# A change to a kernel

A Trainium2 kernel in Tile. Each change is traced through the code before it is run; then its result is given, and at the end why.

## The inputs

From the reference program:

~~~python
D_MODEL = 1024
BATCH = 1
SEQ = 2048
DEPTH = 1
CHUNK = 64
N_META = 16
D_CONV = D_MODEL // 2
N_SB_HEADS = 8
SB_HEAD_DIM = 64
D_SB = N_SB_HEADS * SB_HEAD_DIM
D_MIX = D_CONV + D_SB
CONV_WIDTH = 31
Q_BLOCK = 128
D_IN_PROJ = 3 * D_CONV + 4 * D_SB
RMS_EPS = 1e-6
LN_EPS = 1e-5
kernel_name = "hymba_conformer_stickbreaking_trunk"
_drawn_inputs = setup_inputs
def setup_inputs(seed: int = 0) -> dict:
    key = jax.random.key(seed)
    ks = jax.random.split(key, 12)
    f32 = jnp.float32
    nrm = lambda k, shape, s: jax.random.normal(k, shape, f32) * s
    return {
        "x": nrm(ks[0], (BATCH, SEQ, D_MODEL), 1.0),
        "meta_tokens": nrm(ks[1], (N_META, D_MODEL), 1.0),
        "pre_norm_g": 1.0 + nrm(ks[2], (DEPTH, D_MODEL), 0.02),
        "post_norm_g": 1.0 + nrm(ks[3], (DEPTH, D_MODEL), 0.02),
        "w_in": nrm(ks[4], (DEPTH, D_MODEL, D_IN_PROJ), D_MODEL ** -0.5),
        "conv_w": nrm(ks[5], (DEPTH, CONV_WIDTH, D_CONV), CONV_WIDTH ** -0.5),
        "conv_b": nrm(ks[6], (DEPTH, D_CONV), 0.02),
        "conv_ln_g": 1.0 + nrm(ks[7], (DEPTH, D_CONV), 0.02),
        "conv_ln_b": nrm(ks[8], (DEPTH, D_CONV), 0.02),
        "w_pw2": nrm(ks[9], (DEPTH, D_CONV, D_CONV), D_CONV ** -0.5),
        "b_pw2": nrm(ks[10], (DEPTH, D_CONV), 0.02),
        "w_out": nrm(ks[11], (DEPTH, D_MIX, D_MODEL), D_MIX ** -0.5),
    }
def setup_inputs(seed=0):
    import zlib
    import numpy as np
    out = dict(_drawn_inputs(seed))
    spreads = {}
    factors = {'post_norm_g': 4.248,
     'conv_b': 3.023,
     'conv_ln_g': 4.783,
     'conv_ln_b': 5.923,
     'b_pw2': 3.341}
    for name, (base, spread) in spreads.items():
        noise = np.random.default_rng([zlib.crc32(name.encode()), seed]).standard_normal(out[name].shape)
        drawn = base * np.exp(spread * noise) if base else spread * noise
        out[name] = __import__('jax').numpy.asarray(drawn.astype(out[name].dtype))
    for name, factor in factors.items():
        out[name] = (out[name] * factor).astype(out[name].dtype)
    return out
~~~

## The kernel

This version passes the check below. Parts that the changes do not touch are left out, as marked.

~~~python
from collections import deque
from contextlib import ExitStack
import numpy as np
import concourse.bass as bass
import concourse.tile as tile
from concourse import mybir
from concourse._compat import with_exitstack
from concourse.masks import make_identity
F32 = mybir.dt.float32
F32R = mybir.dt.float32r
BF16 = mybir.dt.bfloat16
AF = mybir.ActivationFunctionType
ALU = mybir.AluOpType
PSUM = bass.MemoryType.PSUM
DRAM = bass.MemoryType.DRAM
P = 128
D = 1024
KD = D // P
SEQ = 2048
NM = 16
TC = 512
NCH = SEQ // TC
NTB = TC // P
CC = 512
NJ = CC // P
NH = 8
HD = 64
CW = 31
HIST = CW - 1
NPROJ = 3584
OC = 256
MS = NM + 1
SCALE = HD ** -0.5
EV, WB, RAWS, PR, EHL = 6, 4, 2, 9, 4
APART = (), (), (2, 3), (1, 2, 3)
LAGS, LEAD = 1.5, 0.2
TAP, APART_TAP = 0.67, 1.25
EARLY = 6
LAG = 3
WINDOW = 10.0
BANKS = {"mm": 2, "T": 4, "av": 1, "cv": 1}
G_A, G_B, G_CG, G_Q, G_K, G_V, G_SG = (4 * i for i in range(7))
def slab_keys():
    for g in range(NPROJ // P):
        for k in range(0, KD, 4):
            yield "w_in", g * P, P, k
    for j in range(NJ):
        yield "w_pw2", j * P, P, 0
    for n in range(0, D, OC):
        for k in range(0, KD, 2):
            yield "w_out", n, OC, k
SHARES = (35.0, 190.0), (77.0, 225.0), (118.0, 225.0), (160.0, 125.0)
def extent(ap):
    return ap.offset, ap.offset + sum((n - 1) * abs(d) for d, n in list(ap.ap)[1:])
class Clock:
    def __init__(self):
        self.ready, self.used, self.free, self.rings = {}, {}, {}, {}
        self.dma = 0.0
        self.soon = []
    def writers(self, ap, before=None):
        return [e for e in self.soon if e.touches(e.outs, ap) and (not before or e.n < before)]
    def readers(self, ap):
        return [e for e in self.soon if e.touches(e.ins, ap)]
    def at(self, ap, before=None):
        late = self.writers(ap, before)
        if late:
            return max(e.at() for e in late) + 1.5
        parts = self.ready.get(ap.name)
        if not parts:
            return 0.0
        lo, hi = extent(ap)
        hit = [t for o, t in parts.items() if lo <= o <= hi]
        return max(hit or parts.values())
    def take(self, tag, bufs, name):
        ring = self.rings.setdefault(tag, deque())
        if len(ring) == bufs:
            self.free[name] = self.used.get(ring.popleft(), 0.0)
        ring.append(name)
    def oldest(self, tag, bufs):
        ring = self.rings.get(tag, ())
        return ring[0] if len(ring) == bufs else None
    def next_free(self, tag, bufs):
        return self.used.get(self.oldest(tag, bufs), 0.0)
class Later:
    count = 0
    def __init__(self, clock, what, ins, outs, engine, date, bank):
        self.clock, self.what, self.ins, self.outs = clock, what, ins, outs
        self.engine, self.date, self.bank = engine, date, bank
        Later.count += 1
        self.n = Later.count
        self.names = {getattr(a, "name", a) for a in (*ins, *outs)}
    @staticmethod
    def touches(mine, ap):
        for m in mine:
            if isinstance(m, str) or isinstance(ap, str):
                if m == ap:
                    return True
            elif m.name == ap.name:
                (a, b), (c, d) = extent(m), extent(ap)
                if a <= d and c <= b:
                    return True
        return False
    def at(self):
        t = max([self.date] + [self.clock.at(a, self.n) for a in self.ins])
        if self.bank:
            t = max(t, self.clock.next_free(self.bank, BANKS[self.bank]))
        return t
class Engine:
    def __init__(self, clock, engine, cost, wait, run):
        self.clock, self.engine, self.cost, self.wait, self.run = clock, engine, cost, wait, run
        self.now = self.work = 0.0
        self.gap = None
    def __getattr__(self, name):
        call = getattr(self.engine, name)
        def issue(out, *args, **kw):
            c = self.clock
            outs = [out] + [kw[k] for k in ("accum_out",) if k in kw]
            ins = [a for a in (*args, *kw.values()) if hasattr(a, "ap")]
            for a in (*ins, *outs):
                for e in c.writers(a):
                    self.run(e)
            for a in outs:
                for e in c.readers(a):
                    self.run(e)
            near = [a for a in ins if a.space != DRAM]
            when = max([c.at(a) for a in near] + [c.free.get(out.name, 0.0)]) + self.wait
            if self.gap:
                self.gap(when)
            n = max(int(np.prod(a.shape[1:])) for a in (out, *args) if hasattr(a, "shape"))
            busy, late = self.cost(name, n, kw)
            start = max(self.now, when)
            self.now = start + busy
            self.work += busy
            done = self.now + late
            if name == "dma_start":
                size = 4 * int(np.prod(out.shape))
                c.dma = max(c.dma, start + 1.6) + size / 370e3
                done = c.dma + 0.7
            for a in outs:
                c.ready.setdefault(a.name, {})[a.offset] = done
            for a in (*outs, *near):
                c.used[a.name] = max(c.used.get(a.name, 0.0), done)
            return call(out, *args, **kw)
        return issue
def pe_cost(name, n, kw):
    return max(4.5e-3 + n * 4.41e-4, 0.108 if n >= 64 else 0.06), 0.19
def dve_cost(name, n, kw):
    if "scan" in name:
        return 0.06 + 2.21e-3 * n, 0.085
    return (0.06 if name == "tensor_tensor" else 0.125) + 1.055e-3 * n, 0.085
def act_cost(name, n, kw):
    extra = sum(hasattr(kw.get(k), "ap") for k in ("scale", "bias")) * 0.08
    return 0.07 + 8.33e-4 * n + extra + (0.15 if "accum_out" in kw else 0.0), 0.1
def pool_cost(name, n, kw):
    if "dma" in name:
        return 0.575, 0.0
    if name == "tensor_tensor":
        return (0.52 if n <= 8 else 0.05 + 2.34e-3 * n), 0.06
    return 0.12 + 9e-4 * n, 0.06
def sp_cost(name, n, kw):
    return 0.42, 0.0
class Stream:
    def __init__(self, pieces, engine):
        self.pieces, self.engine, self.done = pieces, engine, 0.0
        self.need = next(pieces, None)
    def at(self):
        return self.need() if self.need else float("inf")
    def go(self):
        before = self.engine.work
        self.need = next(self.pieces, None)
        self.done += self.engine.work - before
@with_exitstack
def trunk(ctx: ExitStack, tc: tile.TileContext, x, meta, cpack, post_g, wpack, out):
    nc = tc.nc
    w_in, w_pw2, w_out = "w_in", "w_pw2", "w_out"
    clock = Clock()
    soon = clock.soon
    def run(e):
        if e in soon:
            soon.remove(e)
            e.what()
    def force(mark):
        for e in clock.writers(mark):
            run(e)
    def when(what, ins, outs=(), engine=None, date=0.0, tag=None):
        soon.append(Later(clock, what, ins, outs, engine, date, tag))
    pe = Engine(clock, nc.tensor, pe_cost, 0.15, run)
    dve = Engine(clock, nc.vector, dve_cost, 0.04, run)
    act = Engine(clock, nc.scalar, act_cost, 0.04, run)
    pool = Engine(clock, nc.gpsimd, pool_cost, 0.04, run)
    sp = Engine(clock, nc.sync, sp_cost, 0.0, run)
    def in_us(t, what, ins=(), outs=()):
        when(what, ins, outs, date=pe.now + t)
    slab_at = {key: wpack[i] for i, key in enumerate(slab_keys())}
    const = ctx.enter_context(tc.tile_pool(name="const", bufs=1))
    sb = ctx.enter_context(tc.tile_pool(name="sb", bufs=1))
    ps = ctx.enter_context(tc.tile_pool(name="ps", bufs=1, space=PSUM))
    dr = ctx.enter_context(tc.tile_pool(name="dr", bufs=1, space=DRAM))
    hold = set()
    def room(tag, bufs):
        old = clock.oldest(tag, bufs)
        assert old not in hold, old
        while True:
            late = [e for e in soon if old in e.names]
            if not late:
                return
            run(late[0])
    def T(tag, shape, bufs, dt=F32):
        room(tag, bufs)
        t = sb.tile(shape, dt, tag=tag, name=tag, bufs=bufs)
        clock.take(tag, bufs, t.name)
        return t
    def PT(tag, shape):
        bufs = BANKS[tag]
        room(tag, bufs)
        t = ps.tile(shape, F32, tag=tag, name=tag, bufs=bufs)
        clock.take(tag, bufs, t.name)
        return t
    def need(*aps, tag=None, given=None):
        def at():
            if given and not given():
                return 1e6
            t = max([clock.at(a) for a in aps] + [0.0])
            if tag:
                t = max(t, clock.next_free(tag, BANKS[tag]))
            return t + 0.1
        return at
    ident = const.tile([P, P], F32, name="ident")
    make_identity(nc, ident)
    cp = const.tile([P, NJ * CW + KD + 4 * NJ], F32, name="cp")
    cw = cp[:, 0 : NJ * CW].rearrange("p (j w) -> p j w", w=CW)
    o = NJ * CW
    preg = cp[:, o : o + KD]
    o += KD
    convb = cp[:, o : o + NJ]
    lng = cp[:, o + NJ : o + 2 * NJ]
    lnb = cp[:, o + 2 * NJ : o + 3 * NJ]
    bpw = cp[:, o + 3 * NJ : o + 4 * NJ]
    nhalf = const.tile([P, 1], F32, name="nhalf")
    nc.gpsimd.memset(nhalf, -0.5)
    tri = const.tile([P, TC], F32, name="tri")
    nc.gpsimd.memset(tri, 0.0)
    one = nc.gpsimd.to_reg(1.0)
    nc.gpsimd.affine_select(
        tri[:, TC - P :], tri[:, TC - P :], pattern=[[-1, P]], compare_op=ALU.is_gt, fill=one,
        base=0, channel_multiplier=1,
    )
    vcol = [const.tile([P, NJ, NTB], F32, name=f"vcol{i}") for i in range(2)]
    zcol = const.tile([P, 1], F32, name="zcol")
    nc.gpsimd.memset(zcol, 0.0)
    vm = const.tile([P, 2, NJ, P], F32R, name="vm")
    km = const.tile([P, 2, NJ, 2 * NM], F32R, name="km")
    zt = const.tile([P, TC], F32, name="zt")
    cm = const.tile([P, NTB, NH, MS], F32, name="cm")
    sgm = const.tile([P, NTB, NH, MS], F32, name="sgm")
    ct = [const.tile([P, HIST + TC], F32, name=f"ct{j}") for j in range(NJ)]
    def clear():
        for j in range(NJ):
            nc.gpsimd.memset(ct[j][:, 0 : HIST - NM], 0.0)
        nc.gpsimd.memset(km.bitcast(F32), 0.0)
        nc.gpsimd.memset(vm.bitcast(F32), 0.0)
        nc.gpsimd.memset(cm, 0.0)
        nc.gpsimd.memset(sgm, 0.0)
    kscr = dr.tile([NH, 2, HD, NM + SEQ], F32, name="kscr")
    qscr = dr.tile([NJ, 2, P, NM + SEQ], F32, name="qscr")
    vscr = dr.tile([NJ, NM + SEQ, 2 * P], F32, name="vscr")
    sscr = dr.tile([NCH, NJ, P, TC], F32, name="sscr")
    gscr = dr.tile([NCH, NJ, P, TC], F32, name="gscr")
    u_now = []
    xs = {}
    taps, taps_apart = deque(), deque()
    def step():
        for e in list(soon):
            if e in soon and e.at() <= pe.now + LEAD and (
                e.engine is None or e.engine.now <= pe.now + LAGS
            ):
                run(e)
        while taps and dve.now + TAP <= pe.now + LAGS:
            tap()
        while taps_apart and pool.now + APART_TAP <= pe.now + LAGS:
            tap_apart()
    def tap():
        if next(taps[0], None) is None:
            taps.popleft()
    def tap_apart():
        if next(taps_apart[0], None) is None:
            taps_apart.popleft()
    def fill_gap(when):
        dve.gap = None
        while taps and dve.now + TAP <= when:
            tap()
        dve.gap = fill_gap
    dve.gap = fill_gap
    def rstd_of(acc, n, eps, rows=P, cols=1):
        v = T("st1", [P, cols], 5)
        pool.tensor_scalar(v[:rows], acc[:rows], 1.0 / n, eps, op0=ALU.mult, op1=ALU.add)
        r = T("st2", [P, cols], 6)
        pool.tensor_tensor(
            r[:rows], v[:rows], nhalf[:rows].to_broadcast([rows, cols]), op=ALU.pow
        )
        return r
    def ev():
        return T("ev", [P, 1 + NM + TC], EV)[:, : NM + TC]
    def sumsq(t, rows=P):
        junk = T("ev", [P, D], EV, BF16)
        acc = T("st0", [P, 1], 5)
        act.activation(junk[:rows], t, AF.Square, accum_out=acc[:rows])
        return acc
    def split(y, hi, lo, eng=pool, then=None):
        def high():
            act.activation(hi, y, AF.Copy)
            when(low, [hi, y], [lo])
        def low():
            eng.tensor_tensor(lo, y, hi.bitcast(F32), op=ALU.subtract)
            if then:
                then()
        when(high, [y], [hi, lo])
    def finish_off(pieces):
        while True:
            try:
                next(pieces)
            except StopIteration as e:
                return e.value
    def specs():
        def cols(g):
            for j in range(NJ):
                yield w_in, (g + j) * P, P, 0, KD
        def proj_specs(c):
            for j in range(NJ):
                yield w_in, (G_B + j) * P, P, 0, KD
                yield w_in, (G_A + j) * P, P, 0, KD
            yield from cols(G_K)
            yield from cols(G_V)
            yield from cols(G_Q)
        def out_specs(k0, k1):
            for n in range(0, D, OC):
                yield w_out, n, OC, k0, k1
        def chunk(c):
            yield from cols(G_SG)
            if c > 0:
                yield from out_specs(0, KD)
            yield from cols(G_CG)
            for j in range(NJ):
                yield w_pw2, j * P, P, 0, NJ
            yield from proj_specs(c + 1) if c + 1 < NCH else out_specs(0, KD - 1)
# ... lines 346 to 351 left out
    for turn, (w, n0, cols, ka, kb) in specs():
        for k0 in range(ka, kb, 4 * P // cols):
            left[w, n0, cols, k0] = left.get((w, n0, cols, k0), 0) + 1
    again = [key for key, n in left.items() if n > 1]
    wscr = dr.tile([len(again), P, 2, 4 * P], F32, name="wscr")
    place = {key: wscr[i] for i, key in enumerate(again)}
    order = []
    there = set()
    for turn, (w, n0, cols, ka, kb) in specs():
        step_k = 4 * P // cols
        for k0 in range(ka, kb, step_k):
            key = w, n0, cols, k0
            n = (min(k0 + step_k, kb) - k0) * cols
            kept, save = key in there, key not in there and key in place and turn > 0
            if save:
                there.add(key)
            order.append((key, n, kept, save))
    todo_w = deque(order)
    whole = [key for key, n, kept, save in order if not kept]
    at = {key: i for i, key in enumerate(slab_keys())}
    todo_raw = deque(zip(whole[::2], whole[1::2]))
    raws, ready, held, tags = deque(), deque(), [], deque()
    def load_raw():
        while todo_raw and len(raws) < RAWS:
            a, b = todo_raw.popleft()
            assert at[b] == at[a] + 1
            raw = T("wr", [P, 2, 4 * P], RAWS)
            sp.dma_start(raw, wpack[at[a] : at[a] + 2].rearrange("i p n -> p i n"))
            raws.append([raw, 0])
    def prepare(most=WB):
        while most and todo_w:
            if tags.count("w") < WB:
                tag, bufs = "w", WB
            elif not (raws or todo_raw) and tags.count("wr") < RAWS:
                tag, bufs = "wr", RAWS
            else:
                return
            tags.append(tag)
            most -= 1
            key, n, kept, save = todo_w.popleft()
            both = T(tag, [P, 2, 4 * P], bufs, F32R)[:, :, :n]
            if kept:
                sp.dma_start(both.bitcast(F32), place[key][:, :, :n])
            else:
                if not raws:
                    load_raw()
                raw, i = raws[0]
                def keep_it(key=key, both=both):
                    when(
                        lambda: pool.dma_start(place[key], both.bitcast(F32)), [both[:, 1]]
                    )
                split(raw[:, i], both[:, 0], both[:, 1], then=keep_it if save else None)
# ... lines 404 to 410 left out
    def release():
        held.pop()
        tags.popleft()
        prepare()
    def weights(w, n0, cols=P, ka=0, kb=KD):
        parts = []
        for k0 in range(ka, kb, 4 * P // cols):
            if not ready:
                prepare()
            key, both = ready.popleft()
            held.append(key)
            assert key == (w, n0, cols, k0)
            parts.append(both)
        return parts
    def mm3(w, mh, ml, nk, n, last=True, given=None):
        pt = None
        for k0 in range(0, nk, 2):
# ... lines 428 to 430 left out
            yield need(
                *(t for k in ks for t in (*w[k // 4], mh(k), ml(k))),
                tag=None if pt is not None else "mm",
            )
            if pt is None:
# ... lines 436 to 444 left out
    def segs(c, with_meta):
        if c == 0 and with_meta:
            h = (NM + TC) // 2
            return [(0, h), (h, h)]
        return [(NM, TC)]
    def new_u():
        u_now[:] = [T(n, [P, KD, NM + TC], 1, F32R) for n in ("uh", "ul")]
    def load_meta():
        m = T("q2", [P, D], 2)[:NM]
        sp.dma_start(m, meta)
        sp.dma_start(cp, cpack)
        return m
    def meta_norm(m):
        r = rstd_of(sumsq(m, NM), D, 1e-6, NM)
        dve.tensor_scalar(m, m, r[:NM], None, op0=ALU.mult)
    def meta_in(m):
# ... lines 461 to 469 left out
        hi = uh[:, :, 0:NM]
        act.activation(hi, t, AF.Copy)
        dve.tensor_tensor(ul[:, :, 0:NM], t, hi.bitcast(F32), op=ALU.subtract)
        keep["meta"] = True
    def tok():
        return T("tok", [P, 2, D], 2)
    def load_in(c, half):
        t = tok()
        for b in range(2):
            t0 = c * TC + (2 * half + b) * P
            sp.dma_start(t[:, b], x[t0 : t0 + P, :])
            xs[c, 2 * half + b] = t[:, b]
        for b in range(2):
            norm_in(c, 2 * half + b)
    def norm_in(c, tb):
        t = xs[c, tb]
        def measure():
            acc = sumsq(t)
            when(lambda: rate(acc), [acc])
        def rate(acc):
            r = rstd_of(acc, D, 1e-6)
            when(lambda: scale(r), [r, t], [t])
        def scale(r):
            dve.tensor_scalar(t, t, r, None, op0=ALU.mult)
            keep["scaled", c, tb] = True
        when(measure, [t])
    def turn_in(c):
# ... lines 497 to 502 left out
        for k in range(KD):
# ... lines 504 to 509 left out
            g = preg[:, k : k + 1]
            act.activation(uh[:, k, NM:], pt, AF.Copy, scale=g)
            dve.scalar_tensor_tensor(
                ul[:, k, NM:], pt, g, uh[:, k, NM:].bitcast(F32), op0=ALU.mult, op1=ALU.subtract
            )
            keep["turned", c] = k + 1
    def proj(c, g, evac, with_meta):
        yield need(given=lambda: ("turned", c) in keep and (c or "meta" in keep))
        w = weights(w_in, g * P)
        uh, ul = u_now
        for o, n in segs(c, with_meta):
            pt = yield from mm3(
                w, lambda k: uh[:, k, o : o + n], lambda k: ul[:, k, o : o + n], KD, n,
                o + n == NM + TC,
                (lambda k: k < keep["turned", c]) if keep["turned", c] < KD else None,
            )
            evac(pt, o, n)
    def qk_proj(c, g, scr, with_meta):
        for j in range(NJ):
            o0 = 0 if (with_meta and c == 0) else NM
            hilo = []
            def ev_qk(pt, o, n):
                if not hilo:
                    hilo.extend(T("ehl", [P, NM + TC], EHL, F32R) for _ in range(2))
                hi, lo = hilo
                act.activation(hi[:, o : o + n], pt, AF.Copy)
                dve.tensor_tensor(
                    lo[:, o : o + n], pt, hi[:, o : o + n].bitcast(F32), op=ALU.subtract
                )
            yield from proj(c, g + j, ev_qk, with_meta)
            hi, lo = hilo
            def store(j=j, hi=hi, lo=lo):
                cols = slice(c * TC + o0, (c + 1) * TC + NM)
                for i, t in ((0, hi), (1, lo)):
                    if g == G_Q:
                        sp.dma_start(scr[j, i, :, cols], t[:, o0:].bitcast(F32))
                        continue
                    for e in range(2):
                        sp.dma_start(
                            scr[2 * j + e, i, :, cols],
                            t[e * HD : (e + 1) * HD, o0:].bitcast(F32),
# ... lines 551 to 555 left out
            if g == G_Q:
                when(
                    lambda a=(j, hi, lo): meta_scores(*a), [hi, lo], [zt], tag="T",
                    date=pe.now + 1.0,
                )
    def meta_scores(j, hi, lo):
        pt = PT("T", [P, TC])
        zp = pt[: 2 * NM]
        pe.matmul(zp, km[:, 0, j, :], hi[:, NM:], start=True, stop=False)
        pe.matmul(zp, km[:, 0, j, :], lo[:, NM:], start=False, stop=False)
        pe.matmul(zp, km[:, 1, j, :], hi[:, NM:], start=False, stop=True)
        act.activation(zt[2 * j * NM : 2 * (j + 1) * NM], zp, AF.Copy)
    def in_proj(c):
        base = HIST - NM
        for j in range(NJ):
            sgb = []
            def ev_b(pt, o, n):
                if not sgb:
                    sgb.append(T("ehl", [P, NM + TC], EHL))
                act.activation(sgb[0][:, o : o + n], pt, AF.Sigmoid)
            def ev_a(pt, o, n):
                if c > 0:
                    dve.tensor_copy(ct[j][:, 0:HIST], ct[j][:, TC : TC + HIST])
                dve.tensor_tensor(
                    ct[j][:, base + o : base + o + n], pt, sgb[0][:, o : o + n], op=ALU.mult
                )
# ... lines 582 to 587 left out
        yield from qk_proj(c, G_K, kscr, True)
        yield from values(c)
        yield from qk_proj(c, G_Q, qscr, False)
    def values(c):
        for j in range(NJ):
            vts = []
            def ev_v(pt, o, n):
                if not vts:
                    vt = T("ev", [P, 1 + NM + TC], EV)
                    vts.append(vt)
                    if c == 0:
                        pool.memset(vt[:, 0:1], 0.0)
                    else:
                        pool.tensor_copy(
                            vt[:, NM : NM + 1], vcol[(c - 1) % 2][:, j, NTB - 1 :]
                        )
                act.activation(vts[0][:, 1 + o : 1 + o + n], pt, AF.Copy)
            yield from proj(c, G_V + j, ev_v, True)
            def differences(vt, j):
                o = 0 if c == 0 else NM
                dv = T("ev", [P, 1 + NM + TC], EV)[:, : NM + TC]
                pool.tensor_tensor(
                    dv[:, o:], vt[:, o : NM + TC], vt[:, o + 1 :], op=ALU.subtract
                )
                pool.tensor_copy(vcol[c % 2][:, j], vt[:, NM + P :: P])
                when(lambda: turn(dv, j, P, NM, NTB), [dv], ["v"], tag="T")
                if c == 0:
                    when(lambda: turn(dv, j, NM, 0, 1), [dv], ["v"], tag="T")
            def turn(dv, j, rows, t0, nb):
                pt = PT("T", [P, NTB, P])[:rows, :nb]
                for b in range(nb):
                    pe.transpose(pt[:, b], dv[:, t0 + b * rows : t0 + (b + 1) * rows], ident)
                for b in range(0, nb, 2):
                    n = min(2, nb - b)
                    part = T("mixs", [P, 2, 4, HD], 8, F32R)[:rows, 0:n]
                    hi, lo = part[:, :, 0::3, :], part[:, :, 1:3, :]
                    d = pt[:, b : b + n].rearrange("p b (h d) -> p b h d", d=HD)
                    act.activation(hi, d, AF.Copy)
                    dve.tensor_tensor(lo, d, hi.bitcast(F32), op=ALU.subtract)
                    row = c * TC + t0 + b * rows
                    when(
                        lambda row=row, n=n, part=part: sp.dma_start(
                            vscr[j, row : row + n * rows, :].rearrange(
                                "(b p) d -> p b d", p=rows
                            ),
                            part.rearrange("p b k d -> p b (k d)").bitcast(F32),
                        ),
                        [part], ["v"],
                    )
            when(lambda vt=vts[0], j=j: differences(vt, j), [vts[0]], [vcol[c % 2], "v"])
            if c == 0 and j == 0:
                in_us(4.5, meta_k, outs=[km])
    def meta_k():
        force("k")
        for e in range(2):
            rows = slice(e * HD, (e + 1) * HD)
            for i in range(2):
                sp.dma_start(
                    km[rows, i, :, e * NM : (e + 1) * NM].bitcast(F32),
                    kscr[e::2, i, :, 0:NM].rearrange("j d s -> d j s"),
                )
    def meta_v():
        force("v")
        for h in range(NH):
            e, j = h % 2, h // 2
            rows = slice(e * HD, (e + 1) * HD)
            for i in range(2):
                blk = (0 if i == 0 else 1) if e == 0 else (3 if i == 0 else 2)
                sp.dma_start(
                    vm[h * NM : (h + 1) * NM, i, j, rows].bitcast(F32),
                    vscr[j, 0:NM, blk * HD : (blk + 1) * HD],
                )
    def sb_gate(c):
        for j in range(NJ):
            def ev_g(pt, o, n):
                sg = ev()[:, :TC]
                act.activation(sg, pt, AF.Sigmoid)
                dve.tensor_tensor(sg, pt, sg, op=ALU.mult)
                when(lambda j=j: sp.dma_start(gscr[c, j], sg), [sg], ["g"])
            yield from proj(c, G_SG + j, ev_g, False)
    parts = []
# ... lines 669 to 682 left out
    def conv_apart(c, j):
        acc = T("acc", [P, TC], 4)
        def product(w):
            pd = T("pd", [P, TC], 2)
            act.activation(pd, ct[j][:, w : w + TC], AF.Copy, scale=cw[:, j, w : w + 1])
            return pd
        act.activation(
            acc, ct[j][:, 0:TC], AF.Identity, scale=cw[:, j, 0:1], bias=convb[:, j : j + 1]
        )
        pd = product(1)
        for w in range(1, CW):
            yield True
            this, pd = pd, w + 1 < CW and product(w + 1)
            pool.tensor_tensor(acc, acc, this, op=ALU.add)
        accs[c][j] = acc
    def conv_norm(c, accs, sw, xh):
        scaled = []
        def summed():
            if len(accs) == NJ:
                return pe.now
            return max(dve.now, pool.now, pe.now) + 2.0 if taps or taps_apart else 1e6
        yield summed
        while taps:
# ... lines 706 to 708 left out
        def scale(tb, mv):
            r = rstd_of(mv[:, 1:2], 1, 1e-5)
            def times():
                dve.tensor_scalar(xh[tb], xh[tb], r, None, op0=ALU.mult)
                scaled.append(tb)
            when(times, [xh[tb], r], [xh[tb]])
# ... lines 715 to 728 left out
        for j in range(NJ):
# ... lines 730 to 736 left out
            sg = ev()[:, :TC]
            act.activation(sg, pt, AF.Sigmoid, scale=g, bias=b)
            y = ev()[:, :TC]
            act.activation(y, pt, AF.Identity, scale=g, bias=b)
            hi = T("mixs", [P, TC], 8, F32R)
            lo = T("mixs", [P, TC], 8, F32R)
            def swish(y, sg, hi, lo):
                dve.tensor_tensor(y, y, sg, op=ALU.mult)
                split(y, hi, lo)
            when(lambda a=(y, sg, hi, lo): swish(*a), [y, sg], [hi, lo])
            sw.append((hi, lo))
    def conv_gate(c, gates):
        for j in range(NJ):
            def ev_g(pt, o, n):
                act.activation(gates[j], pt, AF.Sigmoid)
                dve.tensor_tensor(gates[j], pt, gates[j], op=ALU.mult)
            yield from proj(c, G_CG + j, ev_g, False)
        keep["gates", c] = True
# ... lines 755 to 768 left out
    def load_q(c, h):
        force("q")
        q2 = T("q2", [P, 2, TC], 2, F32R)
        rows = slice(h % 2 * HD, (h % 2 + 1) * HD)
        for half in range(2):
            sp.dma_start(
                q2[half * HD : (half + 1) * HD].bitcast(F32),
                qscr[h // 2, :, rows, NM + c * TC : NM + (c + 1) * TC].rearrange("i p s -> p i s"),
            )
        return dict(q2=q2, prev=[None] * NTB)
    def load_k(h, kc):
        force("k")
        s0 = NM + kc * TC
        kk = T("kk", [P, TC], 2, F32R)
        sp.dma_start(
            kk.bitcast(F32), kscr[h, :, :, s0 : s0 + TC].rearrange("l d s -> (l d) s")
        )
        return kk
    def load_first(c, force=False):
        if ("first", c) not in keep and (force or (("q", c) in keep and ("z", c - 1) in keep)):
            keep["first", c] = load_q(c, 0), load_k(0, c)
    def attention(c, mixs):
        heads = {}
        def load_v(h, kc):
            if kc == c:
                force("v")
            s0, e = NM + kc * TC, h % 2
            vk = T("vk", [P, NTB, P], 2, F32R)
            sp.dma_start(
                vk.bitcast(F32),
                vscr[h // 2, s0 : s0 + TC, e * P : (e + 1) * P].rearrange(
                    "(b p) d -> p b d", p=P
                ),
            )
            return vk
        def weigh(u, r):
# ... lines 805 to 807 left out
            wd = P * (r + 1) if diag else TC
            wz = max(wd, 256)
            z = PT("T", [P, TC])
            for i in range(2):
# ... lines 812 to 814 left out
                )
            act.activation(z[:, :wd], z[:, :wd], AF.Sigmoid, scale=-SCALE)
            pr = T("pr", [P, TC], PR)
            dve.tensor_tensor_scan(
                pr[:, :wd][:, ::-1], z[:, :wd][:, ::-1],
                tri[:, TC - wd :][:, ::-1] if diag else zcol.to_broadcast([P, TC]),
                1.0 if diag else prev[r][:, 0:1],
                op0=ALU.mult, op1=ALU.max,
            )
            prev[r] = pr
            u["a"].append(pr)
            if kc == 0:
                when(
                    lambda: pool.tensor_copy(cm[:, r, h, NM : NM + 1], pr[:, 0:1]), [pr], [cm]
                )
        def flip(u, b):
# ... lines 831 to 836 left out
            ah = T("ah", [P, TC], 3, F32R)
            act.activation(ah[:, r0 * P :], pt[:, r0 * P :], AF.Copy)
            al = T("al", [P, TC], 3, F32R)
            dve.tensor_tensor(
                al[:, r0 * P :], pt[:, r0 * P :], ah[:, r0 * P :].bitcast(F32), op=ALU.subtract
            )
            u["at"].append((ah, al))
        def gather(u, b):
            r0 = b if u["diag"] else 0
            ah, al = u["at"][b]
            if u["diag"] and b == 0:
                heads[u["h"]]["av"] = PT("av", [P, TC])
# ... lines 849 to 856 left out
        def needs_of(u, b):
            first = u["diag"] and b == 0
            late = c == NCH - 1 and u["h"] >= EARLY and u["kc"] == 0 and b == NTB - 1
            return need(
                *u["at"][b], u["vk"], tag="av" if first else None,
                given=(lambda: "s" in keep) if late else None,
            )
        def finish(h):
# ... lines 865 to 867 left out
            if c == NCH - 1 and h >= EARLY:
                tmp = keep["s"]
                act.activation(tmp[m : m + HD], av[l : l + HD], AF.Copy)
                dve.tensor_tensor(
                    tmp[m : m + HD], av[m : m + HD], tmp[m : m + HD], op=ALU.add
                )
            else:
                tmp, oth = (T("ev", [P, 1 + NM + TC], EV)[m : m + HD, :TC] for _ in range(2))
                act.activation(tmp, av[l : l + HD], AF.Copy)
                act.activation(oth, av[m : m + HD], AF.Copy)
                def total():
                    pool.tensor_tensor(tmp, tmp, oth, op=ALU.add)
                    pool.dma_start(sscr[c, h // 2, m : m + HD], tmp)
                    keep["total", c, h] = True
                when(total, [tmp, oth], [tmp, "s"])
# ... lines 883 to 890 left out
        for i in range(len(order) + 1):
            u = None
            if i < len(order):
                h, kc = order[i]
                u = dict(h=h, kc=kc, diag=kc == c, kk=kk, a=[], at=[])
                if i + 1 < len(order):
                    if order[i + 1][0] != h:
                        heads[h + 1] = load_q(c, h + 1)
                    kk = load_k(*order[i + 1])
            for b in range(NTB if u else len(flips)):
                if b == 1 and not u and c == NCH - 1:
                    fin = meta_keys(c, EARLY, NH, mixs)
                    next(fin)
                if done and (b == 1 or not u and b == 0):
                    done["vk"] = load_v(done["h"], done["kc"])
                if u:
                    yield need(heads[u["h"]]["q2"], u["kk"], tag="T")
                    weigh(u, b)
                if len(pend) >= LAG:
                    yield needs_of(*pend[0])
                    gather(*pend.pop(0))
                if flips and (b or not u or flips[0][0] is not done):
                    f = flips.popleft()
                    yield need(*f[0]["a"], tag="T")
# ... lines 915 to 921 left out
            if i == 1:
# ... lines 923 to 929 left out
                dve.tensor_copy(sgm[:, :, :, 0:NM], pt)
                pool.memset(sgm[:, :, :, NM:], 0.0)
                if c == 0:
                    in_us(15.0, meta_v, outs=[vm])
# ... lines 934 to 939 left out
    def meta_keys(c, h0, h1, mixs):
# ... lines 941 to 948 left out
        bm = ev()[:, :TC].rearrange("p (b h s) -> p b h s", b=NTB, h=NH)
        hold.add(bm.name)
        if part:
            pool.memset(bm, 0.0)
        zm = sgm[:, :, hs, 0:NM]
        act.activation(zm, zm, AF.Sigmoid, scale=-SCALE)
        for r in range(NTB):
            fl = lambda t: t[:, r, hs].rearrange("p h s -> p (h s)")[:, ::-1]
            dve.tensor_tensor_scan(
                fl(sgm), fl(sgm), fl(cm), 0.0, op0=ALU.mult, op1=ALU.max
            )
        when(lambda: pool.tensor_copy(bm[:, :, hs], zm), [sgm], [bm])
        given = {}
        force("s")
        force("g")
        def bring(j):
            sp.dma_start(given[j][1], sscr[c, j])
            sp.dma_start(given[j][0], gscr[c, j])
            when(lambda: rest(j), [given[j][1], vcol[c % 2]], [given[j][1]])
        def rest(j):
            sr = given[j][1]
            s4 = sr.rearrange("p (b t) -> p b t", t=P)
            pool.tensor_tensor(
                s4, s4, vcol[c % 2][:, j].unsqueeze(2).to_broadcast([P, NTB, P]), op=ALU.add
            )
        def fetch(j):
            given[j] = [ev()[:, :TC] for _ in range(2)]
            hold.update(t.name for t in given[j])
            bring(j)
        js = range(h0 // 2, h1 // 2)
        if not part:
            both = [tok().rearrange("p j (i t) -> p j i t", i=2) for _ in range(2)]
            for j in js:
                given[j] = [both[j // 2][:, j % 2, i] for i in range(2)]
                in_us(0.8 * j, lambda j=j: bring(j), outs=[given[j][1]])
        elif not h0:
            fetch(0)
        yield need(bm, tag="T")
        if part and h0:
            given[NJ - 1] = keep["gate"], keep["s"]
            rest(NJ - 1)
        hold.remove(bm.name)
        pt = PT("T", [P, TC])
        for r in range(NTB):
# ... lines 993 to 998 left out
        else:
            ah = T("ah", [P, TC], 3, F32R)
            al = T("al", [P, TC], 3, F32R)
        act.activation(ah, pt, AF.Copy)
        dve.tensor_tensor(al, pt, ah.bitcast(F32), op=ALU.subtract)
        for j in js:
            if j + 1 in js and j + 1 not in given:
                fetch(j + 1)
            gt, sr = given[j]
# ... lines 1008 to 1011 left out
            pe.matmul(pj, vm[:, 1, j, :], ah, start=False, stop=True)
            hold.difference_update((sr.name, gt.name))
            dve.tensor_tensor(sr, pj, sr, op=ALU.add)
            dve.tensor_tensor(sr, sr, gt, op=ALU.mult)
            hi = T("mixs", [P, TC], 8, F32R)
            lo = T("mixs", [P, TC], 8, F32R)
            last = c == NCH - 1 and j == NJ - 1
            split(sr, hi, lo, dve if last else pool)
            mixs.append((hi, lo))
    def out_products(w, mix, ks, half, whole=True):
        bank = None
        for i, k in enumerate(ks):
            wh, wl = (t[:, i % 2, :] for t in w[i // 2])
            if i % 2 == 0:
                nxt = [m for kk in ks[i : i + 2] for m in mix[kk]]
                yield need(wh, wl, *nxt, tag=None if bank is not None else "mm")
            if bank is None:
                bank = PT("mm", [P, 2, OC])
# ... lines 1030 to 1039 left out
    def out_part(y, c):
        yield need(given=lambda: len(mixs[c]) >= NJ - 1)
        mix = mixc[c] + mixs[c]
        for n in range(0, D, OC):
            last = n == D - OC
            w = weights(w_out, n, OC, 0, KD - 1)
            for i in range(2):
                part = out_products(w, mix, range(KD - 1), i, not last)
                if last and i == 1:
                    keep["rest"] = part
# ... lines 1050 to 1053 left out
                else:
                    act.activation(y[i][:, :, n : n + OC], b, AF.Copy)
    def out_last(y, mh, ml):
        def products(o, tb, wh, wl, start, stop):
            h, l = (t[:, tb * P : (tb + 1) * P] for t in (mh, ml))
            pe.matmul(o, h, wh, start=start, stop=False)
            pe.matmul(o, h, wl, start=False, stop=False)
            pe.matmul(o, l, wh, start=False, stop=stop)
        def square(src, acc):
            junk = T("ev", [P, TC], EV, BF16)[:, : src.shape[1]]
            act.activation(junk, src, AF.Square, accum_out=acc)
        pg = keep["pg"]
        edge = TC + OC
        def pair(i):
            os = [], []
            sq, rs = T("sq2", [P, 2, 3], 2), []
            w0, w1 = keep["w", 0], keep["w", 1]
            for b in range(2):
                o = PT("T", [P, TC])
                products(o, 2 * i + b, *w0, True, True)
                os[b].append(o)
                o = PT("T", [P, OC])
                products(o, 2 * i + b, *(t[:, 0:OC] for t in w1), True, True)
                os[b].append(o)
                if b == 0:
                    for e in range(2):
                        o = keep["o"][:, e]
                        products(o, 2 * i + e, *(t[:, OC:] for t in w1), False, e == 1)
                os[b].append(keep["o"][:, b])
            for b in range(2):
                yt = y[i][:, b]
                a, b1, b2 = os[b]
                dve.tensor_tensor(yt[:, 0:TC], yt[:, 0:TC], a, op=ALU.add)
                square(yt[:, 0:TC], sq[:, b, 0:1])
                pool.tensor_tensor(yt[:, 0:TC], yt[:, 0:TC], pg[:, 0], op=ALU.mult)
                dve.tensor_tensor(yt[:, edge:], b2, pg[:, 1, OC:], op=ALU.mult)
                dve.tensor_tensor(yt[:, TC:edge], yt[:, TC:edge], b1, op=ALU.add)
                square(yt[:, TC:edge], sq[:, b, 1:2])
                square(b2, sq[:, b, 2:3])
            for b in range(2):
                yt = y[i][:, b]
                ss = T("ss", [P, 1], 2)
                dve.tensor_reduce(ss, sq[:, b], axis=mybir.AxisListType.X, op=ALU.add)
                rs.append(rstd_of(ss, D, 1e-6))
                dve.tensor_tensor(
                    yt[:, TC:edge], yt[:, TC:edge], pg[:, 1, 0:OC], op=ALU.mult
                )
            for b in range(2):
                tb = 2 * i + b
                for h in range(2):
                    xr, cols = keep["x"][:, 2 * tb + h], slice(h * TC, (h + 1) * TC)
                    dve.scalar_tensor_tensor(
                        xr, y[i][:, b, cols], rs[b], xr, op0=ALU.mult, op1=ALU.add
                    )
                    t0 = (NCH - 1) * TC + tb * P
                    sp.dma_start(out[t0 : t0 + P, cols], xr)
        pair(0)
        keep["o"] = finish_off(keep["rest"])
        pair(1)
    def out_proj(c, mixc, mixs):
# ... lines 1114 to 1117 left out
        for qn in range(D // OC):
            w = weights(w_out, qn * OC, OC)
            cols = slice(qn * OC, (qn + 1) * OC)
            for i in range(2):
                b = yield from out_products(w, mix, range(KD), i)
                t = y[i][:, :, cols]
                for tb in range(2):
                    junk = T("ev", [P, OC], EV, BF16)
                    act.activation(
                        junk, b[:, tb], AF.Square,
                        accum_out=sq[:, 2 * i + tb, qn : qn + 1],
                    )
                act.activation(t, b, AF.Copy)
                pg = ev()[:, :OC].unsqueeze(1)
                sp.dma_start(pg[:, 0], post_g[:, cols].to_broadcast([P, OC]))
                when(
                    lambda t=t, pg=pg: pool.tensor_tensor(
                        t, t, pg.to_broadcast([P, 2, OC]), op=ALU.mult
                    ),
# ... lines 1137 to 1140 left out
        def fetch(n):
            i, tb = pieces[n]
            t = ev()[:, :512]
            t0 = c * TC + tb * P
            sp.dma_start(t, x[t0 : t0 + P, i * 512 : i * 512 + 512])
            when(
                lambda: add(n, t),
                [t, rates[0], y[tb // 2][:, tb % 2, i * 512 : i * 512 + 512]], [t], engine=dve,
            )
        def rate():
            ss = T("ss", [P, NTB], 2)
            dve.tensor_reduce(ss, sq, axis=mybir.AxisListType.X, op=ALU.add)
            rates.append(rstd_of(ss, D, 1e-6, P, NTB))
            fetch(0)
            fetch(1)
        def add(n, t):
# ... lines 1157 to 1163 left out
            t0 = c * TC + tb * P
            when(lambda: pool.dma_start(out[t0 : t0 + P, cols], t), [t])
            if n + 2 < len(pieces):
                fetch(n + 2)
# ... lines 1168 to 1170 left out
    def chain(*gens):
        for g in gens:
            yield from g
    def either(first, second):
        a, b = Stream(first, pe), Stream(second, pe)
        while a.need or b.need:
            yield lambda: min(a.at(), b.at())
            (b if b.at() <= max(pe.now, a.at()) else a).go()
    def move():
        if taps:
            tap()
        elif taps_apart:
            tap_apart()
        else:
            run(min(soon, key=lambda e: e.at()))
    def merge(main, fill, extra, main_us, fill_us):
        main, fill, extra = (Stream(s, pe) for s in (main, fill, extra))
        while main.need or fill.need or extra.need:
            step()
            m, f, e = main.at(), fill.at(), extra.at()
            ahead = fill.done - main.done * fill_us / main_us
            if e <= pe.now:
                s = extra
            elif m <= pe.now and f <= pe.now:
                s = fill if ahead < 0 else main
            elif m <= pe.now and ahead > -WINDOW:
                s = main
            elif f <= pe.now and ahead < WINDOW:
                s = fill
            else:
                s = min((main, fill, extra), key=lambda s: s.at())
                if s.at() > 1e5:
                    move()
                    continue
            s.go()
        return main.done, fill.done, extra.done
# ... lines 1207 to 1221 left out
        yield from either(chain(*one), chain(*two))
    def later_part(c):
        parts.append([tok() for _ in range(2)])
        for i in range(D // TC):
            hi, lo = (T("acc", [P, TC], 4, F32R) for _ in range(2))
            raw = ev()[:, :TC]
            for n in range(i * TC, (i + 1) * TC, OC):
                sp.dma_start(
                    raw[:, n - i * TC : n - i * TC + OC], slab_at[w_out, n, OC, KD - 2][:, OC:]
                )
            keep["w", i] = hi, lo
            split(raw, hi, lo)
        a, b = (T(n, [P, KD, NM + TC], 1)[:, :, :TC] for n in ("uh", "ul"))
        keep["s"], keep["gate"] = a[:, 0], a[:, 1]
        force("g")
        sp.dma_start(a[:, 1], gscr[c, NJ - 1])
        keep["pg"] = a[:, 2:4]
        sp.dma_start(
            a[:, 2:4], post_g.rearrange("o (i n) -> o i n", n=TC).to_broadcast([P, 2, TC])
        )
        keep["x"] = b
        for tb in range(NTB):
            t0 = c * TC + tb * P
            in_us(
                8.0 + 6 * tb,
                lambda tb=tb, t0=t0: sp.dma_start(
                    b[:, 2 * tb : 2 * tb + 2],
                    x[t0 : t0 + P].rearrange("p (i n) -> p i n", n=TC),
                ),
                outs=[b],
            )
        yield from out_part(parts[0], c)
    with tc.manual_schedule(
        engines={e.engine for e in (nc.tensor, nc.vector, nc.scalar, nc.gpsimd, nc.sync)}
    ):
        new_u()
        load_in(0, 0)
        load_in(0, 1)
        m = load_meta()
        load_raw()
        clear()
        while len(soon):
            run(soon[0])
        meta_norm(m)
        prepare()
        spent = [merge(iter(()), either(in_proj(0), either(turn_in(0), meta_in(m))), iter(()), 1, 1)]
        for c in range(NCH):
            fill, extra = [sb_gate(c)], iter(())
            if c > 0:
                fill.append(out_proj(c - 1, mixc[c - 1], mixs[c - 1]))
                extra = meta_keys(c - 1, 0, NH, mixs[c - 1])
            fill.append(tail(c))
            if c + 1 == NCH:
                fill.append(later_part(c))
                extra = chain(extra, meta_keys(c, 0, EARLY, mixs[c]))
            spent.append(
                merge(attention(c, mixs[c]), chain(*fill), extra, *SHARES[c])
            )
        while soon:
            run(soon[0])
        out_last(parts[0], *mixs[-1][-1])
def kernel(**inputs):
    import concourse.bacc as _bacc
    from concourse.bass_utils import run_bass_kernel_spmd as _run
    f = {n: np.asarray(a) for n, a in inputs.items()}
    cols = lambda a: a.reshape(-1, P).T
    cw = f["conv_w"][0].T.reshape(NJ, P, CW).transpose(1, 0, 2).reshape(P, NJ * CW)
    arrays = {
        "x": np.ascontiguousarray(f["x"][0]),
        "meta": np.ascontiguousarray(f["meta_tokens"]),
        "cpack": np.ascontiguousarray(
            np.concatenate(
                [cw, cols(f["pre_norm_g"])]
                + [cols(f[n]) for n in ("conv_b", "conv_ln_g", "conv_ln_b", "b_pw2")],
                axis=1,
            )
        ),
        "post_g": np.ascontiguousarray(f["post_norm_g"]),
        "wpack": np.stack(
            [
                f[w][0][k * P : k * P + 4 * P * P // cols, n : n + cols]
                .reshape(-1, P, cols).transpose(1, 0, 2).reshape(P, 4 * P)
                for w, n, cols, k in slab_keys()
            ]
        ),
    }
    nc = _bacc.Bacc("TRN2", target_bir_lowering=False, num_devices=1)
    aps = {
        n: nc.dram_tensor(n, a.shape, F32, kind="ExternalInput").ap() for n, a in arrays.items()
    }
    out = nc.dram_tensor("out", (SEQ, D), F32, kind="ExternalOutput").ap()
    with tile.TileContext(nc) as tc:
        trunk(tc, out=out, **aps)
    res = _run(nc, [arrays], core_ids=[0])
    return res.results[0]["out"].reshape(1, SEQ, D)
~~~

## The check

Each version is built for the chip and then run in the instruction-level simulator with its race detector on. The run must end, and the outputs must be finite and agree with the reference within bounds. A version can fail by a data race, a semaphore race, a deadlock, NaN or inf, wrong values, a read of memory that it has not written, or a refusal by the build. The simulator fills memory that was never written with NaN and refuses most reads of bytes that still belong to an earlier tile. Tile gives a tile its slot at its first write; tiles of one tag take their slots in the order in which the code first writes them, while other ready work may be reordered; a deadlock over slots is found when the kernel is built.

## Change 1, to the kernel above

~~~diff
--- before.py
+++ after.py
@@ -49,7 +49,7 @@
     for n in range(0, D, OC):
         for k in range(0, KD, 2):
             yield "w_out", n, OC, k
-SHARES = (35.0, 190.0), (77.0, 225.0), (118.0, 225.0), (160.0, 125.0)
+SHARES = (29.8, 172.7), (73.1, 217.8), (116.0, 217.8), (160.4, 138.3)
 def extent(ap):
     return ap.offset, ap.offset + sum((n - 1) * abs(d) for d, n in list(ap.ap)[1:])
 class Clock:
@@ -129,6 +129,9 @@
             n = max(int(np.prod(a.shape[1:])) for a in (out, *args) if hasattr(a, "shape"))
             busy, late = self.cost(name, n, kw)
             start = max(self.now, when)
+            if "Tensor" in type(self.engine).__name__ and start > self.now + 0.1:
+                cands = [(c.at(a), a.name) for a in near] + [(c.free.get(out.name, 0.0), "free " + out.name)]
+                print("DBGS", round(self.now, 1), round(start - self.now, 2), out.name, max(cands))
             self.now = start + busy
             self.work += busy
             done = self.now + late
@@ -198,9 +201,9 @@
     dr = ctx.enter_context(tc.tile_pool(name="dr", bufs=1, space=DRAM))
     hold = set()
     def room(tag, bufs):
-        old = clock.oldest(tag, bufs)
-        assert old not in hold, old
         while True:
+            old = clock.oldest(tag, bufs)
+            assert old not in hold, old
             late = [e for e in soon if old in e.names]
             if not late:
                 return
@@ -1274,12 +1277,14 @@
             if c + 1 == NCH:
                 fill.append(later_part(c))
                 extra = chain(extra, meta_keys(c, 0, EARLY, mixs[c]))
+            print("DBGC", c, pe.now)
             spent.append(
                 merge(attention(c, mixs[c]), chain(*fill), extra, *SHARES[c])
             )
         while soon:
             run(soon[0])
         out_last(parts[0], *mixs[-1][-1])
+        print("DBGE", spent, {n: (round(e.now), round(e.work)) for n, e in dict(pe=pe, dve=dve, act=act, pool=pool, sp=sp).items()}, clock.dma)
 def kernel(**inputs):
     import concourse.bacc as _bacc
     from concourse.bass_utils import run_bass_kernel_spmd as _run
~~~

### Trace

1. The hunks in order.
 - `SHARES`: four pairs of floats change. They are passed to `merge` as `main_us, fill_us`.
 - `Engine.issue`: a debug print under `"Tensor" in type(self.engine).__name__ and start > self.now + 0.1`; it reads `c.at(a)`, `a.name`, `c.free` and `out.name`.
 - `room`: `old = clock.oldest(tag, bufs)` and the assert move inside the `while True`. This touches every tag of `T` and `PT`.
 - Main loop: `print("DBGC", c, pe.now)` is added, and after `out_last` a `print("DBGE", ...)`.

2. SHARES. The use is `ahead = fill.done - main.done * fill_us / main_us`. The ratios go from 5.43, 2.92, 1.91, 0.78 to 5.80, 2.98, 1.88, 0.86. Only the choice between ready pieces of `main` and `fill` depends on them. Could another interleaving break data order? Tile derives RAW/WAR/WAW dependencies from program order, and `issue` runs pending writers (`for e in c.writers(a): self.run(e)`) and readers before an access. Data needed across streams is gated: `gather` in the last chunk by `given=(lambda: "s" in keep) if late`, `out_part` by `len(mixs[c]) >= NJ - 1`, and `proj` by `("turned", c) in keep`. The order of pieces inside one generator does not move.

3. Weights order under a new interleaving. `weights` asserts `key == (w, n0, cols, k0)` against a fixed queue. Does any consumer sit outside `fill`? The attention and `meta_keys` lines shown take no weights; `sb_gate`, `out_proj`, `tail` and `later_part` are all in `chain(*fill)`. The order therefore stays fixed whatever the ratio.

4. Slot order across streams. Tags such as "T" (4 banks), "ev" (6) and "mixs" (8) are shared by the three streams. A deadlock would need a tile first written, in program order, before a last reader of the slot's previous tile is emitted. `room` emits deferred readers first. Readers inside a suspended generator are not in `soon`; for "ev", `bm` and the `given` tiles are guarded by `hold` and an assert. With 6 slots, can the new ratio place more than 6 ev allocations between `bm` and `hold.remove(bm.name)`? In `meta_keys`, `bm` is allocated, then up to two tiles by `fetch(0)`, then `yield need(bm, tag="T")`. For extra, `if e <= pe.now: s = extra` takes it as soon as it is ready, ahead of the ratio. The window is the latency of the scans, several microseconds: NTB scans over `8*17=136` elements are about 0.36 each, about 1.4 in all. Fills take ev tiles at roughly one per projection (24 matmuls of about 0.23, 5.5 us). Margin exists, though partly left-out lines of `finish`, `meta_keys` and `tail` prevent an exact count.

5. `room`. Before: `old` is read once, and the loop runs every pending item naming it. After: `old` is re-read each pass. Case without nested allocation: `run(late[0])` leaves the ring unchanged, so behaviour is identical. Case with nested allocation: `run` of `swish` on "mixs", or `turn` for "T", itself calls `T`/`PT` of the same tag, and `take` pops the ring's oldest. Old code then kept checking the popped name, and the outer `take` would pop a new oldest whose pending readers were never run. New code examines the actual oldest.

6. Does the loop end? Each pass removes one entry of `soon`, and an item can add successors, but those chains are finite (`split`: high, low, then). A nested `room` on a full ring runs the inner item; `run` removes `e` before `e.what()`, so no item recurses into itself. When the ring is not full, `oldest` returns None: `None in hold` is False, and `None in e.names` is False since names are tile or mark strings. The assert may now meet a held name after a nested pop; that would be a true hazard reported at build. The nested pop must bring a held ev to the front, which the margin in step 4 makes unlikely.

7. Debug print in `issue`. `near` holds args with an `ap` and `space != DRAM`; each has `.name`, already used by `c.at` through `ap.name`. `out.name` is used in `c.free.get(out.name, 0.0)`. `cands` always holds the free pair, and `max` over (float, str) pairs compares cleanly. `c.at` is a pure computation, with writers already run. `self.engine` is set in `__init__`, so `__getattr__` is not entered. No instruction is emitted.

8. DBGC and DBGE prints. `spent` exists; `round(e.now)` and `round(e.work)` are floats set in `__init__`; `clock.dma` exists. The comprehension's `e` is local. Harmless.

9. Weighing. No operand, shape, tag count or instruction kind changes; only emission order does. The riskiest place is held "ev" tiles under the altered order, closed by `assert old not in hold, old` together with the immediate priority of `extra`. An ordering fault over slots would surface as a build assertion or slot deadlock, neither of which the printed lines produce. The forecast is a pass with modest residual doubt.

Verdict before the run: it passes the check (chance of passing: 87 in 100).

### Result

The version passed the check.

## Why change 1 passed

A near version deadlocked:

~~~text
DeadlockException: Deadlock detected!
Tile ev_5332 (needed by I-5333, InstActivation from kernel.py::144) is waiting for a slot of tag 'ev' (without tag= or offset=, a tile's tag is its name) of pool 'sb' (bufs=6); all of that tag's slots are held by ev_5287, ev_5302, ev_5313, ev_5316, ev_5327, ev_5329.
Tile w_5407 (needed by I-5408, InstDMACopy from kernel.py::144) is waiting for a slot of tag 'w' (without tag= or offset=, a tile's tag is its name) of pool 'sb' (bufs=4); all of that tag's slots are held by w_5051, w_5252, w_5282, w_5375.
[cut]
~~~

From that version to this one:

~~~diff
--- before.py
+++ after.py
@@ -115,5 +115,4 @@
         def issue(out, *args, **kw):
             c = self.clock
-            print("DBGI", name, type(self.engine).__name__, str(getattr(self.engine,"engine","")), out.name, [a.name for a in (*args, *kw.values()) if hasattr(a, "ap")], round(self.now,1))
             outs = [out] + [kw[k] for k in ("accum_out",) if k in kw]
             ins = [a for a in (*args, *kw.values()) if hasattr(a, "ap")]
@@ -131,4 +130,7 @@
             busy, late = self.cost(name, n, kw)
             start = max(self.now, when)
+            if "Tensor" in type(self.engine).__name__ and start > self.now + 0.1:
+                cands = [(c.at(a), a.name) for a in near] + [(c.free.get(out.name, 0.0), "free " + out.name)]
+                print("DBGS", round(self.now, 1), round(start - self.now, 2), out.name, max(cands))
             self.now = start + busy
             self.work += busy
@@ -200,7 +202,7 @@
     hold = set()
     def room(tag, bufs):
-        old = clock.oldest(tag, bufs)
-        assert old not in hold, old
         while True:
+            old = clock.oldest(tag, bufs)
+            assert old not in hold, old
             late = [e for e in soon if old in e.names]
             if not late:
@@ -211,5 +213,4 @@
         t = sb.tile(shape, dt, tag=tag, name=tag, bufs=bufs)
         clock.take(tag, bufs, t.name)
-        print("DBGT", t.name, "free", clock.free.get(t.name))
         return t
     def PT(tag, shape):
@@ -218,5 +219,4 @@
         t = ps.tile(shape, F32, tag=tag, name=tag, bufs=bufs)
         clock.take(tag, bufs, t.name)
-        print("DBGT", t.name, "free", clock.free.get(t.name))
         return t
     def need(*aps, tag=None, given=None):
@@ -1278,4 +1278,5 @@
                 fill.append(later_part(c))
                 extra = chain(extra, meta_keys(c, 0, EARLY, mixs[c]))
+            print("DBGC", c, pe.now)
             spent.append(
                 merge(attention(c, mixs[c]), chain(*fill), extra, *SHARES[c])
@@ -1284,4 +1285,5 @@
             run(soon[0])
         out_last(parts[0], *mixs[-1][-1])
+        print("DBGE", spent, {n: (round(e.now), round(e.work)) for n, e in dict(pe=pe, dve=dve, act=act, pool=pool, sp=sp).items()}, clock.dma)
 def kernel(**inputs):
     import concourse.bacc as _bacc
~~~

The result rests on `room`. Before a tile is taken, `room` must emit every deferred item that names the tile about to lose its slot. An item it runs may itself allocate the same tag: `differences` waits in `soon` on the "ev" tile `vts[0]` and calls `T("ev", ...)` for `dv`, and `add` can reach `fetch`, which calls `ev()`. The nested `take` pops the ring. Code that read `old` once then rechecks the popped name, and the outer `take` pops a newer tile whose readers still sit in `soon`. Those readers are emitted after the new tile's first write, which waits for them as long as all of the tag's other slots stay held: where it does, and such a reader, or work it depends on, sits behind that write in an engine's order under `manual_schedule`, that is a cycle over slots.

Here `old = clock.oldest(tag, bufs)` is inside the loop, so each pass looks at the real oldest tile. Between the near version and this one only prints differ apart from this move, so it is what removed the deadlock. The message fits: `ev_5332` waits while six tiles hold all 6 slots. The `w_5407` wait is likely downstream. Which holder kept an unemitted reader, and which item nested, the message does not name. The deciding rule comes from the code's ring bookkeeping and from the stated check: tiles of a tag get slots in first-write order. Behaviour on a chip is not run.

The trace in hindsight. The forecast was right. Step 5 decided it: the stale `old` after a nested `take`.
Step 5's example "`swish` on "mixs"" is false: `swish` and `split` allocate nothing, since `hi` and `lo` are taken before. Its example "`turn` for "T"" is false too: `turn` allocates a "T" bank, but it is deferred under the names of the "ev" tile `dv` and the mark "v", so `room` for "T" does not pick it. The step also misses `differences`, the "ev" case. "pending readers were never run" is false: they run later, too late.
Step 4's "roughly one per projection" is false for `out_proj`, whose loop takes two `junk` tiles and one `pg` per `out_products`, three in all; its margin was a guess resting partly on left-out lines.
Step 9 credits `assert old not in hold, old` and stream priority; the assert only detects, and the re-read keeps order.
The pass settles the doubt about held tiles in this build.

To carry over. When an eviction helper runs deferred work that may allocate the same tag, check that it looks up the oldest tile again after each item, especially when a change of shares alters the emission order.
